# A change to a kernel

A Trainium2 kernel in raw Bass. Each change is traced through the code before it is run; then its result is given, and at the end why.

## The inputs

From the reference program:

~~~python
D_MODEL = 1024
BATCH = 1
SEQ = 256
DEPTH = 1
MIX_WIDTH = D_MODEL
SGU_GROUPS = 4
SGU_CH = D_MODEL // 8
SGU_WIDTH = SGU_GROUPS * SGU_CH
CHUNK = 128
DIFF_HEADS = 4
DIFF_QK_DIM = D_MODEL // 16
DIFF_V_DIM = 2 * DIFF_QK_DIM
DIFF_QK_WIDTH = DIFF_HEADS * 2 * DIFF_QK_DIM
DIFF_WIDTH = DIFF_HEADS * DIFF_V_DIM
Q_BLOCK = 128
IN_WIDTH = 2 * SGU_WIDTH + 2 * DIFF_QK_WIDTH + DIFF_WIDTH
MEM_LEN = 256
MEM_HEADS = 4
MEM_HEAD_DIM = D_MODEL // MEM_HEADS
MEM_WIDTH = MEM_HEADS * MEM_HEAD_DIM
N_GROUPS = 4
EXPERTS_PER_GROUP = 8
N_EXPERTS = N_GROUPS * EXPERTS_PER_GROUP
TOP_K = 2
D_EXPERT = D_MODEL // 2
EXPERT_BLOCK = 128
RMS_EPS = 1e-6
LN_EPS = 1e-5
N_MIXERS = 2
ATT_HEADS = 8
ATT_HEAD_DIM = D_MODEL // ATT_HEADS
MOBA_BLOCK = 256
MOBA_TOPK = 3
MOBA_QUERY_CHUNK = 32
MLSTM_HEADS = 8
MLSTM_DV = D_MODEL // MLSTM_HEADS
MLSTM_DQK = MLSTM_DV // 2
MLSTM_CHUNK = 64
GATE_SOFTCAP = 15.0
D_FF = 4 * D_MODEL
N_ATTN_LAYERS = (DEPTH + N_MIXERS - 1) // N_MIXERS
def setup_inputs(seed=0):
    out = dict(first_inputs(seed))
    for name, value in second_inputs(seed + 1).items():
        if name != "x":
            out[name + "_2"] = value
    return out
def setup_inputs(seed=0):
    import zlib
    import numpy as np
    out = dict(_drawn_inputs(seed))
    spreads = {}
    factors = {'sgu_ln_b': 3.914,
     'lambda_k1': 4.558,
     'lambda_q2': 4.616,
     'norm_xq': 2.844,
     'norm_mem': 3.618,
     'b_router_group': 50.016,
     'b_router_expert': 30.916,
     'norm_ffn': 3.055}
    for name, (base, spread) in spreads.items():
        noise = np.random.default_rng([zlib.crc32(name.encode()), seed]).standard_normal(out[name].shape)
        drawn = base * np.exp(spread * noise) if base else spread * noise
        out[name] = __import__('jax').numpy.asarray(drawn.astype(out[name].dtype))
    for name, factor in factors.items():
        out[name] = (out[name] * factor).astype(out[name].dtype)
    return out
~~~

## The kernel

This version passes the check below. Parts that the changes do not touch are left out, as marked.

~~~python
import math
import concourse.bass as bass
from concourse import mybir
F32 = mybir.dt.float32
I32 = mybir.dt.int32
ALU = mybir.AluOpType
ACT = mybir.ActivationFunctionType
AX = mybir.AxisListType.X
P = 128
PIECE = 4096
RING = 9
SLOTS = 64
NEG = -1.0e30
RMS_EPS = 1e-6
LN_EPS = 1e-5
class Steps:
    def __init__(self, nc, name):
        self.sem = nc.alloc_semaphore(name)
        self.count = 0
    def __call__(self, instruction):
        self.count += 1
        instruction.then_inc(self.sem, 1)
        return (self.sem, self.count)
class Handoffs:
    AHEAD = 3
    def __init__(self, nc, prefix):
        names = ("built", "gathered", "rows", "turned", "xT", "routeT", "gate_up", "silu", "hidden",
                 "hidden_turned", "hiddenT", "down", "y", "scattered")
        self.sems = {name: nc.alloc_semaphore(prefix + name) for name in names}
        for name in names:
            nc.gpsimd.sem_inc(self.sems[name], self.AHEAD)
    def wait(self, engine, name, experts):
        engine.wait_ge(self.sems[name], experts + self.AHEAD)
    def signal(self, name, instruction):
        instruction.then_inc(self.sems[name], 1)
def build_program(nc, a, out):
    _, S, D = a["x"].shape
    NH = S // P
    KC = D // P
    M = a["mem"].shape[1]
    GROUPS, CHUNK = a["sgu_b"].shape[1:]
    SGU = GROUPS * P
    DQK = a["lambda_q1"].shape[1]
    DH = 4
    MH = 4
    MHD = D // MH
    NG = a["w_router_group"].shape[2]
    NE = a["w_router_expert"].shape[2]
    EPG = NE // NG
    DE = a["w_gate"].shape[3]
    H2 = 8
    DFF = a["w_up_2"].shape[2]
    LAMBDA_INIT = 0.8 - 0.6 * math.exp(-0.3 * 0)
    assert (S, D, M, CHUNK, DE, KC, NH) == (256, 1024, 256, 128, 512, 8, 2)
    HALF = KC // 2
    JT = P // SLOTS
    assert JT in (2, 4)
    PE, DVE, SC, POOL, SP = nc.tensor, nc.vector, nc.scalar, nc.gpsimd, nc.sync
    pe, dve, act, pool = Steps(nc, "pe_steps"), Steps(nc, "dve_steps"), Steps(nc, "act_steps"), Steps(nc, "pool_steps")
    waited = {}
    def wait(engine, *steps):
        for s in steps:
            if s is None:
                continue
            sem, value = s
            key = (id(engine), id(sem))
            if waited.get(key, 0) < value:
                engine.wait_ge(sem, value)
                waited[key] = value
    ring = nc.alloc_sbuf_tensor("ring", [P, RING * PIECE], F32)
    arena = [nc.alloc_sbuf_tensor(f"arena{i}", [P, 2048], F32) for i in range(7)]
    bc = nc.alloc_sbuf_tensor("gain_rows", [P, 1024], F32)
    ident = nc.alloc_sbuf_tensor("ident", [P, P], F32)
    ones = nc.alloc_sbuf_tensor("ones", [P, P], F32)
    alibi = nc.alloc_sbuf_tensor("alibi", [P, S], F32)
    iota = nc.alloc_sbuf_tensor("iota", [P, P], F32)
    gains = nc.alloc_sbuf_tensor("gains", [P, 6, KC], F32)
    small = nc.alloc_sbuf_tensor("small", [P, 128], F32)
    pos = nc.alloc_sbuf_tensor("pos", [P, NH, NE + 1], F32)
    wts = nc.alloc_sbuf_tensor("wts", [P, NH, NE + 1], F32)
    spill_flag = nc.alloc_sbuf_tensor("spill_flag", [1, 1], I32)
    banks = [nc.alloc_psum_tensor(f"bank{i}", [P, 512], F32) for i in range(8)]
    bank_free = [None] * 8
    def tok(t):
        return t[:, :].rearrange("p (h n) -> p h n", h=NH)
    def chunks(t):
        return t[:, :].rearrange("p (c t) -> p c t", t=S)
    X, XN, XT = tok(arena[0]), tok(arena[1]), chunks(arena[2])
    slot_sem = [nc.alloc_semaphore(f"slot{i}") for i in range(RING)]
    released = []
    def slot(p):
        s = p % RING
        return ring[:, s * PIECE:(s + 1) * PIECE]
    def landed(p):
        return (slot_sem[p % RING], 16 * (p // RING + 1))
    def cols(w, lo, n=512):
        return w.rearrange("(p c) n -> p c n", c=KC)[:, :, lo:lo + n]
    def natural(w, lo, n=512):
        return w.rearrange("(c p) n -> p c n", p=P)[:, :, lo:lo + n]
    w_in, w_out = a["w_in"][0], a["w_out"][0]
    w_kv, w_q, w_om = a["w_kv_mem"][0], a["w_q_mem"][0], a["w_o_mem"][0]
    Z_V, Z_U, Z_Q, Z_K, Z_VAL = range(5)
    first = [cols(w_in, SGU), cols(w_in, 0), cols(w_in, 2 * SGU), cols(w_in, 2 * SGU + 512), cols(w_in, 2 * SGU + 1024),
             natural(w_out, 0), natural(w_out, 512),
             cols(w_kv, 0), cols(w_kv, 512), cols(w_kv, 1024), cols(w_kv, 1536),
             cols(w_q, 0), cols(w_q, 512), natural(w_om, 0), natural(w_om, 512)]
    P_OUT, P_KV, P_QM, P_OM = 5, 7, 11, 13
    NFIRST = len(first)
    w_qkv, w_o2, w_up2, w_down2 = a["attn_w_qkv_2"][0], a["attn_w_o_2"][0], a["w_up_2"][0], a["w_down_2"][0]
    second = ([cols(w_qkv, 512 * i) for i in range(6)] + [natural(w_o2, 0), natural(w_o2, 512)]
              + [cols(w_up2, 512 * i) for i in range(DFF // 512)]
              + [w_down2.rearrange("(c p) n -> p c n", p=P)[:, 4 * i:4 * i + 4, :] for i in range(DFF // 512)])
    P_SECOND = NFIRST + 3 * NE
    P_QKV, P_O2, P_UP, P_DOWN = P_SECOND, P_SECOND + 6, P_SECOND + 8, P_SECOND + 8 + DFF // 512
    def load_piece(p, src):
        n = src.shape[2]
        SP.dma_start(slot(p).rearrange("p (c n) -> p c n", n=n), src).then_inc(slot_sem[p % RING], 16)
    def W8(p):
        return slot(p).rearrange("p (c n) -> p c n", c=KC)
    loads = {}
    def load(name, dst, src, engine=SC):
        if name not in loads:
            loads[name] = [nc.alloc_semaphore("load_" + name), 0]
        loads[name][1] += 16
        engine.dma_start(dst, src).then_inc(loads[name][0], 16)
        return (loads[name][0], loads[name][1])
    x_in = load("x", X, a["x"][0].rearrange("(h p) d -> p h d", p=P))
    G_MIX, G_XQ, G_MEM, G_FFN, G_PRE2, G_FFN2 = range(6)
    for i, name in enumerate(("norm_mix", "norm_xq", "norm_mem", "norm_ffn", "norm_mix_pre_2", "norm_ffn_pre_2")):
        gains_in = load("gains", gains[:, i, :], a[name][0].rearrange("(p c) -> p c", c=KC))
    for p in range(RING):
        load_piece(p, first[p])
    vv = arena[5][:, 0:1024].rearrange("p (h n) -> p h n", h=NH)
    sgu_raw = arena[6][:, 0:512].rearrange("p (g s) -> p g s", g=GROUPS)
    sgu_wT = arena[5][:, 1024:1536].rearrange("p (g t) -> p g t", g=GROUPS)
    sgu_in = load("sgu", sgu_raw, a["sgu_w"][0].rearrange("g t s -> t g s"))
    sgu_in = load("sgu", bc[:, 0:512], a["sgu_ln_g"].rearrange("l g c -> l (g c)").partition_broadcast(P)
                  .rearrange("q l n -> q (l n)"))
    sgu_in = load("sgu", bc[:, 512:1024], a["sgu_ln_b"].rearrange("l g c -> l (g c)").partition_broadcast(P)
                  .rearrange("q l n -> q (l n)"))
    sgu_bias = arena[6][0:1, 512:1024]
    sgu_in = load("sgu", sgu_bias, a["sgu_b"].rearrange("l g c -> l (g c)"))
    lam_rows = arena[6][:, 1024:1024 + 4 * DQK].rearrange("p (i n) -> p i n", i=4)
    for i, name in enumerate(("lambda_q1", "lambda_k1", "lambda_q2", "lambda_k2")):
        lam_in = load("lambda", lam_rows[:, i, :], a[name].partition_broadcast(P).rearrange("q l n -> q (l n)"))
    subln = small[:, 0:1]
    lam_in = load("lambda", subln, a["diff_subln"].rearrange("l (p o) -> p (l o)", o=1))
    minus_half = small[:, 8:16]
    pool_const = pool(POOL.memset(ident[:, :], 0.0))
    pool(POOL.memset(ones[:, :], 1.0))
    pool(POOL.memset(minus_half, -0.5))
    wait(POOL, pool_const)
    ident_ready = pool(POOL.affine_select(out=ident[:, :], in_=ident[:, :], compare_op=ALU.not_equal, fill=1.0,
                                          base=0, pattern=[[-1, P]], channel_multiplier=1))
    al0 = pool(POOL.iota(alibi[:, :], pattern=[[1, S]], base=-P, channel_multiplier=-1,
                         allow_small_or_imprecise_dtypes=True))
    wait(POOL, al0)
    alibi_ready = pool(POOL.affine_select(out=alibi[:, :], in_=alibi[:, :], compare_op=ALU.is_ge, fill=NEG,
                                          base=P, pattern=[[-1, S]], channel_multiplier=1))
    iota_ready = pool(POOL.iota(iota[:, :].rearrange("p (j s) -> p j s", j=JT), pattern=[[0, JT], [1, SLOTS]], base=0,
                                channel_multiplier=0, allow_small_or_imprecise_dtypes=True))
    turn = [0]
    def next_bank(limit=8):
        b = turn[0] % limit
        turn[0] += 1
        wait(PE, bank_free[b])
        return b
    def rms_scale(src, n, squares, col, *ready):
        sums = small[:, col:col + NH]
        wait(SC, *ready)
        wait(DVE, *ready)
        q0 = act(SC.activation(squares[:, 0, :], src[:, 0, :], ACT.Square, accum_out=sums[:, 0:1]))
        q1 = dve(DVE.tensor_tensor_reduce(squares[:, 1, :], src[:, 1, :], src[:, 1, :], 1.0, 0.0, ALU.mult,
                                          ALU.add, sums[:, 1:2]))
        return rsqrt(sums, n, RMS_EPS, q0, q1)
    def rsqrt(sums, n, eps, *ready):
        wait(DVE, *ready)
        v = dve(DVE.tensor_scalar(sums, sums, 1.0 / n, eps, ALU.mult, ALU.add))
        wait(POOL, v)
        return pool(POOL.tensor_tensor(sums, sums, minus_half[:, 0:sums.shape[1]], ALU.pow))
    def scale_halves(dst, src, col, *ready):
        wait(DVE, *ready)
        wait(SC, *ready)
        s0 = dve(DVE.tensor_scalar(dst[:, 0, :], src[:, 0, :], small[:, col:col + 1], None, ALU.mult))
        s1 = act(SC.activation(dst[:, 1, :], src[:, 1, :], ACT.Copy, scale=small[:, col + 1:col + 2]))
        return s0, s1
    def transpose_gained(dst, src, gain, free, *ready):
# ... lines 188 to 190 left out
        for c2 in range(KC // 2):
# ... lines 192 to 197 left out
            for c in range(2):
                k = 2 * c2 + c
                if c2 % 2:
                    wait(SC, t, gains_in, *free)
                    e = act(SC.activation(dst[:, k, :], banks[b][:, c * S:(c + 1) * S], ACT.Copy,
                                          scale=gains[:, gain, k:k + 1]))
                else:
# ... lines 205 to 210 left out
    def token_major(lhs, p, h, *ready):
        wait(PE, landed(p), *ready)
        b = next_bank()
        w = W8(p)
        for k in range(KC):
            last = PE.matmul(banks[b][:, :], lhs[:, k, h * P:(h + 1) * P], w[:, k, :], start=k == 0, stop=k == KC - 1)
        return b, pe(last)
    def transposed(rhs, p, pair, *ready):
        wait(PE, landed(p), *ready)
        b = next_bank()
        w = W8(p)
        for n in range(2):
            o = (2 * pair + n) * P
            for k in range(KC):
                last = PE.matmul(banks[b][:, n * S:(n + 1) * S], w[:, k, o:o + P], rhs[:, k, :],
                                 start=k == 0, stop=k == KC - 1)
        return b, pe(last)
    def evacuate(dst, b, step, *free, scale=1.0, func=None, on_act=True):
        if on_act:
            wait(SC, step, *free)
            bank_free[b] = act(SC.activation(dst, banks[b][:, :], func or ACT.Copy, scale=scale))
        else:
            wait(DVE, step, *free)
            bank_free[b] = dve(DVE.tensor_scalar(dst, banks[b][:, :], scale, None, ALU.mult))
        return bank_free[b]
    def add_residual(b, step, h, lo):
        wait(DVE, step)
        xs = X[:, h, lo:lo + 512]
        bank_free[b] = dve(DVE.tensor_tensor(xs, banks[b][:, :], xs, ALU.add))
        return bank_free[b]
    def release(step):
        released.append(step)
        p = len(released) - 1 + RING
        if p < NFIRST:
            wait(SP, step)
            load_piece(p, first[p])
    r = rms_scale(X, D, XN, 16, x_in)
    scaled = scale_halves(XN, X, 16, r)
    xT = transpose_gained(XT, XN, G_MIX, (), *scaled)
    wait(PE, sgu_in)
    b = next_bank()
    for g in range(GROUPS):
        last = PE.transpose(banks[b][:, g * P:(g + 1) * P], sgu_raw[:, g, :], ident[:, :])
# ... lines 254 to 262 left out
    for h in range(NH):
        b, s = token_major(XT, Z_V, h, *xT)
        v_done.append(evacuate(v[:, h, :], b, s, func=ACT.Gelu))
    release(s)
# ... lines 267 to 275 left out
    def each(s):
        return s.unsqueeze(2).to_broadcast([P, G8, P])
    def per_half(row):
        return row.unsqueeze(1).to_broadcast([P, NH, SGU])
# ... lines 280 to 284 left out
    n3 = dve(DVE.tensor_tensor(vg, vg, each(mean), ALU.subtract))
    wait(DVE, n3, *xT)
    n4 = dve(DVE.tensor_tensor(sq, vg, vg, ALU.mult))
    wait(DVE, n4)
# ... lines 289 to 341 left out
    SCR = 2
# ... lines 343 to 348 left out
    for qb in range(NH):
# ... lines 350 to 353 left out
        for h in range(DH):
# ... lines 355 to 361 left out
            for i in range(2):
                rows = slice(i * DQK, (i + 1) * DQK)
                last = PE.matmul(banks[b2[i]][:, 0:nk], qT[rows, h, qb * P:(qb + 1) * P], kT[rows, h, 0:nk],
                                 start=True, stop=True)
            s_step = pe(last)
# ... lines 367 to 394 left out
            wait(SC, t9, aT_read[u])
            t10 = act(SC.activation(aT[:, 0:qb + 1, :].rearrange("p k q -> p (k q)"), banks[b][:, 0:nk], ACT.Copy))
            bank_free[b] = t10
            wait(PE, t10, vv_done)
# ... lines 399 to 406 left out
        wait(SC, aT_read[u], *o_free)
        w1 = act(SC.activation(o_sb.rearrange("p h n -> p (h n)"), banks[7][:, :], ACT.Copy))
        bank_free[7] = w1
        osq = arena[5][:, 1536:2048].rearrange("p (h n) -> p h n", n=P)
# ... lines 411 to 424 left out
        mixed_diff = act(SC.activation(mixedT[:, 4:8, qb * P:(qb + 1) * P],
                                       banks[b][:, :].rearrange("p (h t) -> p h t", t=P), ACT.Copy,
                                       scale=small[:, 1:2]))
        bank_free[b] = mixed_diff
# ... lines 429 to 455 left out
    scaled = scale_halves(XN, X, 16, r)
    xT = transpose_gained(XT, XN, G_XQ, (), *scaled)
    qmT = chunks(arena[6])
    for j in range(2):
        for pair in range(2):
            b, s = transposed(XT, P_QM + j, pair, *xT)
            c = 4 * j + 2 * pair
            qm_done = evacuate(qmT[:, c:c + 2, :].rearrange("p c t -> p (c t)"), b, s, mixed_read)
# ... lines 464 to 467 left out
    MSCALE = float(MHD) ** -0.5
# ... lines 469 to 513 left out
    x2 = []
    for half in range(2):
        for h in range(NH):
            b, s = token_major(omT, P_OM + half, h, om_done)
            x2.append(add_residual(b, s, h, 512 * half))
        release(s)
    om_read = s
    NR = NG + NE
    wr = arena[3][:, 0:KC * NR].rearrange("p (c n) -> p c n", c=KC)
    rb = arena[3][:, 320:320 + NR]
    wait(SC, pT_read[0], pT_read[1])
    load("router", wr[:, :, 0:NG], a["w_router_group"][0].rearrange("(p c) n -> p c n", c=KC))
    load("router", wr[:, :, NG:NR], a["w_router_expert"][0].rearrange("(p c) n -> p c n", c=KC))
    load("router", rb[:, 0:NG], a["b_router_group"].partition_broadcast(P).rearrange("q l n -> q (l n)"))
    router_in = load("router", rb[:, NG:NR], a["b_router_expert"].partition_broadcast(P).rearrange("q l n -> q (l n)"))
    wait(POOL, pT_read[0], pT_read[1])
    tri = arena[3][:, 384:512]
    tri0 = pool(POOL.memset(tri, 1.0))
    wait(POOL, tri0)
    tri_ready = pool(POOL.affine_select(out=tri, in_=tri, compare_op=ALU.is_gt, fill=0.0, base=0, pattern=[[1, P]],
                                        channel_multiplier=-1))
    rank = arena[3][:, 512:544]
    rank_ready = pool(POOL.iota(rank, pattern=[[-1, NE]], base=NE, channel_multiplier=0,
                                allow_small_or_imprecise_dtypes=True))
    r = rms_scale(X, D, XN, 16, *x2, sc_read[0], sc_read[1])
    scaled = scale_halves(XN, X, 16, r)
    xT = transpose_gained(XT, XN, G_FFN, (), *scaled)
    wait(PE, router_in, *xT)
    b = next_bank()
    for h in range(NH):
        for k in range(KC):
            last = PE.matmul(banks[b][:, h * 64:h * 64 + NR], XT[:, k, h * P:(h + 1) * P], wr[:, k, :],
                             start=k == 0, stop=k == KC - 1)
    s = pe(last)
    R = arena[3]
    def tile3(at, n):
        return R[:, at:at + NH * n].rearrange("p (h n) -> p h n", h=NH)
    logits = tile3(560, NR)
    top, gate_g = tile3(640, 1), tile3(642, 1)
    eg, hot_g, pick = tile3(656, NG), tile3(664, NG), tile3(672, NG)
    el = tile3(688, EPG)
    tmp = tile3(704, NE)
    m1, m2, e2, den = tile3(768, 1), tile3(770, 1), tile3(772, 1), tile3(774, 1)
    hot1, hot2, el2 = tile3(784, EPG), tile3(800, EPG), tile3(816, EPG)
    wsel, asel = tile3(832, EPG), tile3(848, EPG)
    assigned, weight = tile3(864, NE), tile3(928, NE)
    def V(ins, *ready):
        s = dve(ins)
        wait(DVE, s)
        return s
    def wide(ap, n):
        return ap.to_broadcast([P, NH, n])
    wait(DVE, s, router_in, rank_ready)
    V(DVE.tensor_tensor(logits, banks[b][:, 0:128].rearrange("p (h n) -> p h n", h=NH)[:, :, 0:NR],
                        rb.unsqueeze(1).to_broadcast([P, NH, NR]), ALU.add))
    bank_free[b] = (dve.sem, dve.count)
    def first_max(hot, top_, src, n):
        V(DVE.tensor_reduce(top_, src, AX, ALU.max))
        V(DVE.tensor_tensor(hot, src, wide(top_, n), ALU.is_equal))
        V(DVE.tensor_tensor(hot, hot, rank[:, 0:n].unsqueeze(1).to_broadcast([P, NH, n]), ALU.mult))
        V(DVE.tensor_reduce(den, hot, AX, ALU.max))
        V(DVE.tensor_tensor(hot, hot, wide(den, n), ALU.is_equal))
    lg = logits[:, :, 0:NG]
    first_max(hot_g, top, lg, NG)
    g1 = V(DVE.tensor_tensor(eg, lg, wide(top, NG), ALU.subtract))
    wait(SC, g1)
    g2 = act(SC.activation(eg, eg, ACT.Exp))
    wait(DVE, g2)
    V(DVE.tensor_reduce(gate_g, eg, AX, ALU.add))
    V(DVE.reciprocal(gate_g, gate_g))
    for h in range(NH):
        V(DVE.tensor_tensor(tmp[:, h, :].rearrange("p (g e) -> p g e", g=NG),
                            logits[:, h, NG:NR].rearrange("p (g e) -> p g e", g=NG),
                            hot_g[:, h, :].unsqueeze(2).to_broadcast([P, NG, EPG]), ALU.mult))
        V(DVE.tensor_reduce(el[:, h, :], tmp[:, h, :].rearrange("p (g e) -> p e g", g=NG), AX, ALU.add))
    first_max(hot1, m1, el, EPG)
    V(DVE.scalar_tensor_tensor(out=el2, in0=hot1, scalar=-3.0e38, in1=el, op0=ALU.mult, op1=ALU.add))
    first_max(hot2, m2, el2, EPG)
    g3 = V(DVE.tensor_tensor(e2, m2, m1, ALU.subtract))
    wait(SC, g3)
    g4 = act(SC.activation(e2, e2, ACT.Exp))
    wait(DVE, g4)
    V(DVE.tensor_scalar(den, e2, 1.0, None, ALU.add))
    V(DVE.reciprocal(den, den))
    V(DVE.tensor_tensor(den, den, gate_g, ALU.mult))
    V(DVE.tensor_tensor(e2, e2, den, ALU.mult))
    V(DVE.tensor_tensor(wsel, hot1, wide(den, EPG), ALU.mult))
    V(DVE.tensor_tensor(el2, hot2, wide(e2, EPG), ALU.mult))
    V(DVE.tensor_tensor(wsel, wsel, el2, ALU.add))
    V(DVE.tensor_tensor(asel, hot1, hot2, ALU.add))
    for h in range(NH):
        for dst, sel in ((assigned, asel), (weight, wsel)):
            V(DVE.tensor_tensor(dst[:, h, :].rearrange("p (g e) -> p g e", g=NG),
                                sel[:, h, :].unsqueeze(1).to_broadcast([P, NG, EPG]),
                                hot_g[:, h, :].unsqueeze(2).to_broadcast([P, NG, EPG]), ALU.mult))
    V(DVE.memset(pos[:, :, NE:NE + 1], -1.0))
    V(DVE.memset(wts[:, :, NE:NE + 1], 0.0))
    weights_ready = V(DVE.tensor_copy(wts[:, :, 0:NE], weight))
    wait(PE, weights_ready, tri_ready)
    b = next_bank()
    PE.matmul(banks[b][:, 0:NE], tri, assigned[:, 0, :], start=True, stop=True)
    PE.matmul(banks[b][:, NE:2 * NE], tri, assigned[:, 1, :], start=True, stop=False)
    PE.matmul(banks[b][:, NE:2 * NE], ones[:, :], assigned[:, 0, :], start=False, stop=True)
    PE.matmul(banks[b][:, 2 * NE:3 * NE], ones[:, :], assigned[:, 0, :], start=True, stop=False)
    s = pe(PE.matmul(banks[b][:, 2 * NE:3 * NE], ones[:, :], assigned[:, 1, :], start=False, stop=True))
    wait(DVE, s)
    place = pos[:, :, 0:NE]
    V(DVE.tensor_scalar(place, banks[b][:, 0:2 * NE].rearrange("p (h n) -> p h n", h=NH), 1.0, None, ALU.add))
    V(DVE.tensor_tensor(place, place, assigned, ALU.mult))
    V(DVE.tensor_scalar(place, place, -1.0, None, ALU.add))
    V(DVE.tensor_reduce(den[:, 0, :], banks[b][:, 2 * NE:3 * NE], AX, ALU.max))
    routed = V(DVE.tensor_scalar(spill_flag[:, :], den[0:1, 0, :], float(SLOTS), None, ALU.is_gt))
    bank_free[b] = routed
    ACC = banks[0:4]
    GATH, GU, DN, MISC = banks[4:8]
    NGU = 2 * DE // JT
    NY = D // JT
    E3 = arena[3]
    ROWS = arena[4][:, 0:512]
    XTE = arena[4][:, 512:1024]
    SILU = arena[4][:, 1024:1024 + DE // JT]
    HID = arena[4][:, 1280:1280 + DE // JT]
    HT = arena[4][:, 1536:2048]
    YS = arena[5][:, 0:NY]
    ONEHOT = arena[5][:, 512:512 + 3 * NH * SLOTS].rearrange("p (j h s) -> p j h s", j=3, h=NH)
    ROUTE = arena[5][:, 1024:1024 + 3 * NH * P].rearrange("p (j h s) -> p j h s", j=3, h=NH)
    ROUTET = arena[6][:, 0:3 * NH * P].rearrange("p (j h t) -> p j h t", j=3, h=NH)
    SP_IOTA = arena[6][:, 1024:1024 + P]
    hn = XN.rearrange("t h (p c) -> t h c p", c=KC)
    gain_ffn = gains[:, G_FFN, :]
    HCH = DE // JT // P
    CPT = KC // JT
    wait(DVE, om_read)
    wait(SC, om_read)
    for b in range(8):
        wait(PE, bank_free[b])
    wait(PE, *x2)
    for h in range(NH):
        for j in range(2):
            last = PE.matmul(ACC[2 * h + j][:, :], ident[:, :], X[:, h, 512 * j:512 * (j + 1)], start=True, stop=True,
                             skip_group_check=True)
    residual_in = pe(last)
    wait(DVE, iota_ready)
    def build(q, e, j, places, turned):
        q.wait(DVE, "turned", turned)
        for h in range(NH):
            DVE.tensor_scalar(ONEHOT[:, j, h, :], places[:, 0:SLOTS], pos[:, h, bass.ds(e, 1)], None, ALU.is_equal)
        for h in range(NH):
            last = DVE.tensor_scalar(ROUTE[:, j, h, :], places[:, :], pos[:, h, bass.ds(e, 1)], wts[:, h, bass.ds(e, 1)],
                                     ALU.is_equal, ALU.mult)
        q.signal("built", last)
    def gather(q, n, j):
        q.wait(PE, "built", n + 1)
        q.wait(PE, "xT", n)
        for h in range(NH):
            for t in range(JT):
                last = PE.matmul(GATH[t * SLOTS:(t + 1) * SLOTS, 0:CPT * P], ONEHOT[:, j, h, :],
                                 hn[:, h, t * CPT:(t + 1) * CPT, :], start=h == 0, stop=h == NH - 1,
                                 tile_position=(0, t * SLOTS), skip_group_check=True)
        q.signal("gathered", last)
    def rows_out(q, n):
        q.wait(SC, "gathered", n + 1)
        q.wait(SC, "turned", n)
        q.signal("rows", SC.activation(ROWS[:, 0:CPT * P], GATH[:, 0:CPT * P], ACT.Copy))
    def turn_rows(q, n, j, hidden_read):
        q.wait(PE, "rows", n + 1)
        for c in range(CPT):
            PE.transpose(GATH[:, c * P:(c + 1) * P], ROWS[:, c * P:(c + 1) * P], ident[:, :])
        q.wait(PE, "routeT", n)
        q.wait(PE, "hiddenT", hidden_read)
        for h in range(NH):
            last = PE.transpose(MISC[:, h * P:(h + 1) * P], ROUTE[:, j, h, :], ident[:, :])
        q.signal("turned", last)
    def xT_out(q, n):
        q.wait(DVE, "turned", n + 1)
        for c in range(CPT):
            g = gain_ffn[:, c::CPT].unsqueeze(2).to_broadcast([P, JT, SLOTS])
            last = DVE.tensor_tensor(XTE[:, c * P:(c + 1) * P].rearrange("p (t s) -> p t s", t=JT),
                                     GATH[:, c * P:(c + 1) * P].rearrange("p (t s) -> p t s", t=JT), g, ALU.mult)
        q.signal("xT", last)
    def routeT_out(q, n, j, scattered):
        q.wait(SC, "turned", n + 1)
        q.wait(SC, "scattered", scattered)
        q.signal("routeT", SC.activation(ROUTET[:, j, :, :].rearrange("p h t -> p (h t)"), MISC[:, 0:NH * P],
                                         ACT.Copy))
    def gate_up(q, n, w):
        q.wait(PE, "xT", n + 1)
        q.wait(PE, "hidden", n)
        wgu = ring[:, w * PIECE:(w + 2) * PIECE].rearrange("p (m c n) -> p m c n", m=2, c=KC)
        for k in range(KC):
            o = (k % CPT) * P + (k // CPT) * SLOTS
            for t in range(JT):
                last = PE.matmul(GU[t * SLOTS:(t + 1) * SLOTS, 0:NGU], XTE[:, o:o + SLOTS],
                                 wgu[:, :, k, t * (DE // JT):(t + 1) * (DE // JT)], start=k == 0, stop=k == KC - 1,
                                 tile_position=(0, t * SLOTS), skip_group_check=True)
        q.signal("gate_up", last)
    def silu_out(q, n):
        q.wait(SC, "gate_up", n + 1)
        q.wait(SC, "hidden", n)
        q.signal("silu", SC.activation(SILU, GU[:, 0:DE // JT], ACT.Silu))
    def hidden_out(q, n):
        q.wait(DVE, "silu", n + 1)
        q.wait(DVE, "hidden_turned", n)
        q.signal("hidden", DVE.tensor_tensor(HID, GU[:, DE // JT:NGU], SILU, ALU.mult))
    def turn_hidden(q, n, route_read):
        q.wait(PE, "hidden", n + 1)
        q.wait(PE, "hiddenT", n)
        q.wait(PE, "routeT", route_read)
        for i in range(HCH):
            last = PE.transpose(MISC[:, 256 + i * P:256 + (i + 1) * P], HID[:, i * P:(i + 1) * P], ident[:, :])
        q.signal("hidden_turned", last)
    def hiddenT_out(q, n):
        q.wait(SC, "hidden_turned", n + 1)
        q.wait(SC, "down", n)
        q.signal("hiddenT", SC.activation(HT[:, 0:HCH * P], MISC[:, 256:256 + HCH * P], ACT.Copy))
    def down(q, n, w):
        q.wait(PE, "hiddenT", n + 1)
        q.wait(PE, "y", n)
        wd = ring[:, (w + 2) * PIECE:(w + 3) * PIECE].rearrange("p (c n) -> p c n", n=D)
        K4 = DE // P
        for k in range(K4):
            o = (k % HCH) * P + (k // HCH) * SLOTS
            for t in range(JT):
                last = PE.matmul(DN[t * SLOTS:(t + 1) * SLOTS, 0:NY], HT[:, o:o + SLOTS],
                                 wd[:, k, t * NY:(t + 1) * NY], start=k == 0, stop=k == K4 - 1,
                                 tile_position=(0, t * SLOTS), skip_group_check=True)
        q.signal("down", last)
    def y_out(q, n):
        q.wait(DVE, "down", n + 1)
        q.wait(DVE, "scattered", n)
        q.signal("y", DVE.tensor_copy(YS, DN[:, 0:NY]))
    def scatter(q, n, j, halves, signal=True):
        q.wait(PE, "y", n + 1)
        q.wait(PE, "routeT", n + 1)
        for h in halves:
            for t in range(JT):
                o = (t * NY) % 512
                last = PE.matmul(ACC[2 * h + t * NY // 512][:, o:o + NY],
                                 ROUTET[t * SLOTS:(t + 1) * SLOTS, j, h, :], YS[t * SLOTS:(t + 1) * SLOTS, :],
                                 start=False, stop=True, tile_position=(t * SLOTS, 0), skip_group_check=True)
        if signal:
            q.signal("scattered", last)
    w_gate = a["w_gate"][0].rearrange("e (p c) n -> e p (c n)", c=KC)
    w_up = a["w_up"][0].rearrange("e (p c) n -> e p (c n)", c=KC)
    w_down = a["w_down"][0].rearrange("e (c p) n -> e p c n", p=P)
    def expert_loads(e, w, sems):
        for i, src in enumerate((w_gate, w_up)):
            SP.dma_start(ring[:, (w + i) * PIECE:(w + i + 1) * PIECE],
                         src[bass.ds(e, 1), :, :].rearrange("o p n -> (o p) n")).then_inc(sems[i], 16)
        SP.dma_start(ring[:, (w + 2) * PIECE:(w + 3) * PIECE].rearrange("p (c n) -> p c n", n=D),
                     w_down[bass.ds(e, 1), :, :, :].rearrange("o p c n -> (o p) c n")).then_inc(sems[2], 16)
    def weights_of(n0, i, part):
        p = NFIRST + 3 * n0 + part
        return slot_sem[p % RING], 16 * (p // RING + 1) + 16 * i
    q = Handoffs(nc, "moe_")
    def step(n, n0, i, route_next=True, scatter_prev=True, build_next=True):
        w = (NFIRST + 3 * n0) % RING
        j = n0 % 3
        if build_next:
            build(q, n + 2, (j + 2) % 3, iota, n)
        if route_next:
            gather(q, n + 1, (j + 1) % 3)
            rows_out(q, n + 1)
        for part in (0, 1):
            PE.wait_ge(*weights_of(n0, i, part))
        gate_up(q, n, w)
        silu_out(q, n)
        hidden_out(q, n)
        if route_next:
            turn_rows(q, n + 1, (j + 1) % 3, n)
            xT_out(q, n + 1)
            routeT_out(q, n + 1, (j + 1) % 3, n - 1)
        if scatter_prev:
            scatter(q, n - 1, (j + 2) % 3, (0,), signal=False)
        turn_hidden(q, n, n + 2 if route_next else n + 1)
        hiddenT_out(q, n)
        if scatter_prev:
            scatter(q, n - 1, (j + 2) % 3, (1,))
        PE.wait_ge(*weights_of(n0, i, 2))
        down(q, n, w)
        y_out(q, n)
    def expert_stream(n, n0, *read):
        w = (NFIRST + 3 * n0) % RING
        if read:
            wait(SP, *read)
        else:
            q.wait(SP, "gate_up", n - 2)
            q.wait(SP, "down", n - 2)
        expert_loads(n, w, [slot_sem[w], slot_sem[w + 1], slot_sem[w + 2]])
    expert_stream(0, 0, *released[NFIRST - RING:NFIRST - RING + 3])
    expert_stream(1, 1, *released[NFIRST - RING + 3:NFIRST - RING + 6])
    wait(SP, *released[NFIRST - RING + 6:NFIRST - RING + 9])
    build(q, 0, 0, iota, 0)
    build(q, 1, 1, iota, 0)
    gather(q, 0, 0)
    rows_out(q, 0)
    turn_rows(q, 0, 0, 0)
    xT_out(q, 0)
    routeT_out(q, 0, 0, 0)
    step(0, 0, 0, scatter_prev=False)
    ROUNDS = (NE - 2) // 3
    assert NE == 2 + 3 * ROUNDS
    with nc.Fori(0, ROUNDS) as i:
        for j in range(3):
            expert_stream(i * 3 + (2 + j), 2 + j)
            step(i * 3 + (1 + j), 1 + j, i)
    step(NE - 1, NE - 1, 0, route_next=False, build_next=False)
    scatter(q, NE - 1, (NE - 1) % 3, (0, 1))
    engines = (PE, DVE, SC, POOL, SP)
    for engine in engines:
        wait(engine, routed)
    spill = nc.values_load(spill_flag[0:1, 0:1], min_val=0, max_val=1)
    sq = Handoffs(nc, "spill_")
    spill_sem = [nc.alloc_semaphore(f"spill_weights{i}") for i in range(3)]
    spill_iota_sem = nc.alloc_semaphore("spill_iota")
    SPILL_W = 3
    passes = S // SLOTS - 1
    with nc.If(spill > 0):
        for engine in engines:
            q.wait(engine, "scattered", NE)
        for m in range(passes):
            if m:
                sq.wait(DVE, "built", m * NE)
            DVE.tensor_scalar(SP_IOTA, iota[:, :], float(SLOTS * (m + 1)), None, ALU.add).then_inc(spill_iota_sem, 1)
            DVE.wait_ge(spill_iota_sem, m + 1)
            with nc.Fori(0, NE) as e:
                n = e + m * NE
                sq.wait(SP, "down", n)
                expert_loads(e, SPILL_W, spill_sem)
                build(sq, e, 0, SP_IOTA, n)
                gather(sq, n, 0)
                rows_out(sq, n)
                turn_rows(sq, n, 0, n)
                xT_out(sq, n)
                routeT_out(sq, n, 0, n)
                for i in (0, 1):
                    PE.wait_ge(spill_sem[i], (n + 1) * 16)
                gate_up(sq, n, SPILL_W)
                silu_out(sq, n)
                hidden_out(sq, n)
                turn_hidden(sq, n, n + 1)
                hiddenT_out(sq, n)
                PE.wait_ge(spill_sem[2], (n + 1) * 16)
                down(sq, n, SPILL_W)
                y_out(sq, n)
                scatter(sq, n, 0, (0, 1))
        for engine in engines:
            sq.wait(engine, "scattered", passes * NE)
    released2 = []
    def release2(step=None):
        released2.append(step)
        k = len(released2) - 1 + RING
        if k < len(second):
            wait(SP, step)
            load_piece(P_SECOND + k, second[k])
    for k in range(RING):
        if k % 3 == 0:
            q.wait(SP, "gate_up", NE - 2 + k // 3)
            q.wait(SP, "down", NE - 2 + k // 3)
        load_piece(P_SECOND + k, second[k])
    def gain_row(name, src, *free):
        wait(SC, *free)
        return load(name, bc[:, :], src.partition_broadcast(P).rearrange("q l n -> q (l n)"))
    final_in = gain_row("norm_final", a["norm_final"].rearrange("(l n) -> l n", l=1), vn_done)
    q.wait(DVE, "scattered", NE)
    q.wait(SC, "scattered", NE)
    def drain(bank_of, *ready):
        done = []
        for h in range(NH):
            for j in range(2):
                b = bank_of(h, j)
                e = SC if j else DVE
                wait(e, *ready)
                o = XN[:, h, 512 * j:512 * (j + 1)]
                bank_free[b] = act(SC.activation(o, banks[b][:, :], ACT.Copy)) if j else dve(DVE.tensor_copy(o, banks[b][:, :]))
                done.append(bank_free[b])
        return done
    def rms_rows(squares, gain_in, *ready):
        r = rms_scale(XN, D, squares, 16, *ready)
        scaled = scale_halves(XN, XN, 16, r)
        wait(DVE, gain_in, *scaled)
        return [dve(DVE.tensor_tensor(XN[:, h, :], XN[:, h, :], bc[:, :], ALU.mult)) for h in range(NH)]
    drained = drain(lambda h, j: 2 * h + j)
    for b in range(4, 8):
        bank_free[b] = drained[-2]
    normed = rms_rows(tok(arena[2]), final_in, *drained)
    wait(DVE, *normed)
    x_ready = dve(DVE.tensor_copy(X, XN))
    mix_post_in = gain_row("mix_post", a["norm_mix_post_2"], x_ready)
    r = rms_scale(X, D, tok(arena[2]), 16, x_ready)
    scaled = scale_halves(XN, X, 16, r)
    xT = transpose_gained(XT, XN, G_PRE2, (r,), *scaled)
    q2T, k2T, v2, o2T = chunks(arena[3]), chunks(arena[4]), tok(arena[5]), chunks(arena[6])
    DH2 = D // H2
    piece = P_QKV
    for dst, scale in ((q2T, float(DH2) ** -0.5), (k2T, 1.0)):
        for j in range(2):
            for pair in range(2):
                b, s = transposed(XT, piece, pair, *xT)
                c = 4 * j + 2 * pair
                qk_done = evacuate(dst[:, c:c + 2, :].rearrange("p c t -> p (c t)"), b, s, x_ready, scale=scale)
# ... lines 915 to 924 left out
    for h in range(H2):
# ... lines 926 to 935 left out
        s_step = pe(last)
        wait(DVE, s_step, sc_read[u], *xT)
        for qb in range(NH):
            nk = (qb + 1) * P
# ... lines 940 to 964 left out
        pTf = pT.rearrange("p k q -> p (k q)")
        t7 = act(SC.activation(pTf[:, 0:3 * P], banks[b][:, 0:3 * P], ACT.Copy))
        bank_free[b] = t7
        wait(PE, t7, v_done)
# ... lines 969 to 975 left out
    def post_norm(bank_of, steps, gain_in):
        drained = drain(bank_of, *steps)
        normed = rms_rows(tok(arena[2]), gain_in, *drained)
        done = []
        for h in range(NH):
            wait(DVE, normed[h])
            done.append(dve(DVE.tensor_tensor(X[:, h, :], X[:, h, :], XN[:, h, :], ALU.add)))
        return done
# ... lines 984 to 993 left out
    scaled = scale_halves(XN, X, 16, r)
    xT = transpose_gained(XT, XN, G_FFN2, (), *scaled)
    def hidden2(f, n=1):
        return arena[3 + f // 8][:, (f % 8) * S:(f % 8 + n) * S]
    for j in range(DFF // 512):
        for pair in range(2):
            b, s = transposed(XT, P_UP + j, pair, *xT)
            f = 4 * j + 2 * pair
            wait(SC, steps[-1])
# ... lines 1003 to 1008 left out
    NDOWN = DFF // 512
# ... lines 1010 to 1021 left out
    stored = nc.alloc_semaphore("stored")
# ... lines 1023 to 1026 left out
INPUTS = ("x", "mem", "norm_mix", "w_in", "sgu_ln_g", "sgu_ln_b", "sgu_w", "sgu_b", "lambda_q1", "lambda_k1",
# ... lines 1028 to 1031 left out
def kernel(**inputs):
    import numpy as np
    import concourse.bacc as bacc
    from concourse.bass_utils import run_bass_kernel_spmd
    nc = bacc.Bacc("TRN2", target_bir_lowering=False, num_devices=1)
    arrays, aps = {}, {}
    for name in INPUTS:
        arrays["in_" + name] = np.ascontiguousarray(inputs[name])
        aps[name] = nc.dram_tensor("in_" + name, arrays["in_" + name].shape, F32, kind="ExternalInput").ap()
    out = nc.dram_tensor("out_0", arrays["in_x"].shape, F32, kind="ExternalOutput").ap()
    build_program(nc, aps, out)
    return run_bass_kernel_spmd(nc, [arrays], core_ids=[0]).results[0]["out_0"]
~~~

## The check

Each version is built for the chip and then run in the instruction-level simulator with its race detector on. The run must end, and the outputs must be finite and agree with the reference within bounds. A version can fail by a data race, a semaphore race, a deadlock, NaN or inf, wrong values, a read of memory that it has not written, or a refusal by the build. The simulator fills memory that was never written with NaN and refuses most reads of bytes that still belong to an earlier tile.

## Change 1, to the kernel above

~~~diff
--- before.py
+++ after.py
@@ -9,7 +9,7 @@
 P = 128
 PIECE = 4096
 RING = 9
-SLOTS = 64
+SLOTS = 32
 NEG = -1.0e30
 RMS_EPS = 1e-6
 LN_EPS = 1e-5
~~~

### Trace

1. The diff has one hunk: `SLOTS = 64` becomes 32. `JT = P // SLOTS` goes from 2 to 4, and `assert JT in (2, 4)` holds. Derived values: NGU = 1024/4 = 256, NY = 256, CPT = 2, HCH = 512/4/128 = 1, passes = 256/32 - 1 = 7. Touched, among others: iota, ONEHOT, ROUTE's places, GATH, ROWS, XTE, GU, SILU, HID, MISC, HT, DN, YS, ROUTET slices, the ACC banks, the spill threshold and the spill counts.

2. Build. iota is viewed `"p (j s) -> p j s"` with j=4 and s=32, so each row is 0..31 four times. ONEHOT occupies arena5 512..703, clear of YS at 0..255 and ROUTE at 1024..1791. `places[:, 0:SLOTS]` gives 32 columns, matching `ONEHOT[:, j, h, :]`. Every range shrinks or stays.

3. Gather. For t=0..3 the output is `GATH[t * SLOTS:(t + 1) * SLOTS, 0:CPT * P]`: partitions 0, 32, 64, 96, with 256 columns. The moving operand is `hn[:, h, t * CPT:(t + 1) * CPT, :]`, chunks 2t and 2t+1, also 256 columns. The h=0 start in each t clears only its own 32-partition quadrant, so h=1 accumulates correctly. These are different column tiles of one bank, which the Trainium skill's PSUM page allows at once on disjoint partitions.

4. Does the chunk order survive the turn? XTE column cc*128 + t*32 + s holds chunk 2t+cc. gate_up reads `o = (k % CPT) * P + (k // CPT) * SLOTS`: k=0 at 0, k=3 at 128+32=160, k=7 at 128+96=224. Each agrees. `gain_ffn[:, c::CPT]` yields chunks c, c+2, c+4, c+6: four entries for JT=4. Closed.

5. Gate, up and down. `wgu[:, :, k, t*128:(t+1)*128]` is 2×128 = 256 columns = NGU. SILU reads GU 0..127 and HID uses 128..255. One transpose puts hidden index t*128+p at HT column t*32+s. down uses `o = (k % HCH) * P + (k // HCH) * SLOTS` = 32k, against w_down chunk k. The values are right. DN receives 256 columns in four quadrants, and YS copies all of them.

6. Scatter. Here t selects row tiles: `ROUTET[t * SLOTS:(t + 1) * SLOTS, j, h, :]` and `tile_position=(t * SLOTS, 0)`, so K=32 at rows 0, 32, 64, 96, with 128 output partitions. The target is `ACC[2 * h + t * NY // 512][:, o:o + NY]` with `o = (t * NY) % 512`. For h=0:
t=0: bank 0, columns 0..255, row tile 0
t=1: bank 0, columns 256..511, row tile 32
t=2: bank 1, columns 0..255, row tile 64
t=3: bank 1, columns 256..511, row tile 96
For h=1 the same pairs fall in banks 2 and 3. Values and coverage are right, and the bits set by `residual_in`'s full-width start matmuls let every add accumulate.

7. Can t=0 and t=1 run together in bank 0? At 64 slots NY was 512, so t=0 wrote bank 2h and t=1 bank 2h+1: each row tile had its own bank. Now two neighbouring PE instructions on different row tiles write one bank over all four quadrants. The Trainium skill's PSUM page says different row tiles may not access the same bank at once, that software must order them, and that disjoint columns do not help. Its TensorE page has such matmuls start about 4 ns apart; their in-order start and finish leaves the streams overlapping. No wait stands between them: both `q.wait` calls precede the loops, and the only signal follows the last matmul. The same holds for t=2 and t=3, for every expert, and in the spill path. The suspicion stands.

8. Does another pair have this shape? The score matmuls use row halves `slice(i * DQK, (i + 1) * DQK)` but write `banks[b2[i]]`; the lines choosing b2 are left out, and this change does not reach them.

9. Spill. The flag compares with `float(SLOTS)` = 32, and seven passes start at 32, 64, ..., 224, covering 256 tokens. `spill_sem` reaches 224*16 = 3584, and `"built"` waits run m*32 to 192. Each pass makes 32 increments of every handoff, so the counts match. Whether the branch runs depends on routing data not visible.

10. Space and liveness: no tile grows, and handoff order is independent of JT. transpose_gained, partly left out, does not decide this.

11. Forecast: arithmetic and counts hold for JT=4. The fault is scatter's t=0/t=1 pair sharing bank 0, first met in step 1's scatter of expert 0 and present on every schedule. It is a PSUM bank conflict between unordered row tiles. The remaining doubt is whether the detector treats row tiles as concurrent; otherwise the version would pass.

Verdict before the run: it fails with a data race (chance of passing: 30 in 100).

### Result

The version failed with a data race.

~~~text
PsumBankConflict: PSUM bank conflict (core 0): PE WRITE(bank0) and the earlier PE WRITE(bank0) both use PSUM bank 0, partitions 0-31, and nothing orders them: the earlier instruction is PE instruction #675 and engine PE is only synchronized with PE instructions through #638. PSUM collision: two Tensor Engine matmuls from different row tiles (stationary operands at SBUF partitions 0 and 32, tiling mode 32x128) write the same PSUM bank quadrant (partitions 0-127 and 0-127) without ordering. The PE array runs different row tiles of one tiling mode concurrently; on trn2 this is NRT error 1004 (PSUM_COLLISION) at 4 or more fp32 columns per matmul and silently wrong sums at 1-2 columns.
Prior Instruction I-1640 :  PE Matmult wait:S[moe_routeT]>=R[PE_tmp_1576] out=[dt.float32@bank0_set:[[512, 128], [1, 256]]] in=[dt.float32@arena5_set:[[2048, 32], [1, 256]], dt.float32@arena6_set:[[2048, 32], [1, 128]]] start_tensor_calc=False stop_tensor_calc=True tile_size=(32, 128) tile_position=(0, 0) 
Current Instruction I-1641 :  PE Matmult out=[dt.float32@bank0_set+256:[[512, 128], [1, 256]]] in=[dt.float32@arena5_set+65536:[[2048, 32], [1, 256]], dt.float32@arena6_set+65536:[[2048, 32], [1, 128]]] start_tensor_calc=False stop_tensor_calc=True tile_size=(32, 128) tile_position=(32, 0) 
~~~

## Trying a fix

Step 7 found it: I-1640 and I-1641 are expert 0's t=0 and t=1 scatter matmuls, 32x128 tiles at SBUF partitions 0 and 32, both in bank0, columns 0 and 256 onward. The repair needs a completion wait between row tiles sharing a bank, for both halves.

~~~diff
--- before.py
+++ after.py
@@ -26,5 +26,5 @@
     def __init__(self, nc, prefix):
         names = ("built", "gathered", "rows", "turned", "xT", "routeT", "gate_up", "silu", "hidden",
-                 "hidden_turned", "hiddenT", "down", "y", "scattered")
+                 "hidden_turned", "hiddenT", "down", "y", "scattered", "banked0", "banked1")
         self.sems = {name: nc.alloc_semaphore(prefix + name) for name in names}
         for name in names:
@@ -746,10 +746,16 @@
         q.wait(PE, "y", n + 1)
         q.wait(PE, "routeT", n + 1)
+        per_bank = 512 // NY
         for h in halves:
-            for t in range(JT):
-                o = (t * NY) % 512
-                last = PE.matmul(ACC[2 * h + t * NY // 512][:, o:o + NY],
-                                 ROUTET[t * SLOTS:(t + 1) * SLOTS, j, h, :], YS[t * SLOTS:(t + 1) * SLOTS, :],
-                                 start=False, stop=True, tile_position=(t * SLOTS, 0), skip_group_check=True)
+            for i in range(per_bank):
+                if i:
+                    q.wait(PE, f"banked{h}", n + 1)
+                for t in range(i, JT, per_bank):
+                    o = (t * NY) % 512
+                    last = PE.matmul(ACC[2 * h + t * NY // 512][:, o:o + NY],
+                                     ROUTET[t * SLOTS:(t + 1) * SLOTS, j, h, :], YS[t * SLOTS:(t + 1) * SLOTS, :],
+                                     start=False, stop=True, tile_position=(t * SLOTS, 0), skip_group_check=True)
+                if i + 1 < per_bank:
+                    q.signal(f"banked{h}", last)
         if signal:
             q.signal("scattered", last)
~~~

Tiles 0 and 2 use separate banks; tiles 1 and 3 follow only after tile 2 completes, which comes after tile 0. Each half's semaphore gains one increment per expert, on top of three initial ones, so n + 1 matches. Between experts, `y_out` waits for every earlier scatter, and the next scatter waits for it. Risks are four extra semaphores, the dynamic waits, and a fault in the seven spill passes that the first failure hid. Chance of passing: 85 in 100.

The patched version passed the check.

The run confirms the patch on the simulated path; the patched version was not run on a chip. It cures the fault in both halves, main and spill, and keeps 32 slots. It gives up the overlap of tiles 0 and 2 with tiles 1 and 3. Tile 1 needs only tile 0's completion, so its wait for tile 2, in another bank, is slightly more order than needed. Whether the spill branch ran is not shown.

## Why change 1 failed

The deciding rule is on the Trainium skill's PSUM page: different row tiles may not write one bank × quadrant at the same time, whatever their columns, and software has to order them. Before the change, JT = 2 and NY = 512 gave each row tile its own bank within a half, so `scatter` needed no wait inside its loops.

A chip would meet the fault too: that page gives error 1004 at 4 or more fp32 columns per matmul, and each matmul here has 256. This kernel was not run on a chip.

The trace in hindsight. The forecast was right. Step 7 decided it, on the bank map of step 6. The result settles the doubt left in step 11, whether the detector treats row tiles as concurrent: it does. Step 7's further pair, t=2 with t=3 in bank 1, follows from the same arithmetic but was not reported; the patched version separates that pair by the same wait. Step 8 stopped at the left-out lines choosing `b2`: it claimed only that this change does not reach those matmuls, and nothing about their banks. Whether the spill branch ran remains unknown.

To carry over. When a change alters how many row tiles a packed matmul loop uses, recompute the PSUM bank of each tile's output; unordered matmuls from different row tiles of one tiling mode must not share a bank × quadrant, even at disjoint columns.
